# A change to a kernel

A Trainium2 kernel in raw Bass. Each change is traced through the code before it is run; then its result is given, and at the end why.

## The inputs

From the reference program:

~~~python
D_MODEL = 1024
BATCH = 1
SEQ = 1024
DEPTH = 2
GRID_W = 64
HEAD_DIM = 64
N_BRANCH = 4
BRANCH_W = 256
Q_BLOCK = 128
ROPE_THETA = 10000.0
EPS = 1e-6
NEG_INF = -1e30
MLA_HEADS = 4
MLA_Q_LORA = 256
MLA_KV_LORA = 128
MLA_NOPE = 64
MLA_ROPE = 32
MLA_V = 64
GQA_HEADS = 4
GQA_KV_HEADS = 2
DIL_PATTERNS = ((128, 1), (512, 4), (2048, 16))
DIL_GROUPS = 3
DIL_HEADS = 4
WIN_HEADS = 4
WIN_KV_HEADS = 2
WIN_HALF = 128
WIN_BLOCK = 128
T5_BUCKETS = 32
T5_MAX_DIST = 1024
T5_HEADS = DIL_GROUPS * DIL_HEADS + WIN_HEADS
IN_WIDTHS = (
    MLA_Q_LORA, MLA_KV_LORA, MLA_ROPE,
    GQA_HEADS * HEAD_DIM, GQA_KV_HEADS * HEAD_DIM, GQA_KV_HEADS * HEAD_DIM,
    DIL_GROUPS * DIL_HEADS * HEAD_DIM, DIL_GROUPS * DIL_HEADS * HEAD_DIM, DIL_GROUPS * DIL_HEADS * HEAD_DIM,
    WIN_HEADS * HEAD_DIM, WIN_KV_HEADS * HEAD_DIM, WIN_KV_HEADS * HEAD_DIM,
    N_BRANCH * BRANCH_W,
    N_BRANCH * D_MODEL,
)
IN_WIDTH = sum(IN_WIDTHS)
_drawn_inputs = setup_inputs
def setup_inputs(seed: int = 0) -> dict:
    key = jax.random.key(seed)
    ks = jax.random.split(key, 16)
    f32 = jnp.float32
    def nrm(k, shape, scale):
        return jax.random.normal(k, shape, f32) * scale
    def gain(k, shape):
        return 1.0 + 0.05 * jax.random.normal(k, shape, f32)
    return {
        "x": nrm(ks[0], (BATCH, SEQ, D_MODEL), 1.0),
        "norm_g": gain(ks[1], (DEPTH, D_MODEL)),
        "w_in": nrm(ks[2], (DEPTH, D_MODEL, IN_WIDTH), D_MODEL ** -0.5),
        "mla_q_norm_g": gain(ks[3], (DEPTH, MLA_Q_LORA)),
        "mla_kv_norm_g": gain(ks[4], (DEPTH, MLA_KV_LORA)),
        "w_mla_q_up": nrm(ks[5], (DEPTH, MLA_Q_LORA, MLA_HEADS * (MLA_NOPE + MLA_ROPE)), MLA_Q_LORA ** -0.5),
        "w_mla_kv_up": nrm(ks[6], (DEPTH, MLA_KV_LORA, MLA_HEADS * (MLA_NOPE + MLA_V)), MLA_KV_LORA ** -0.5),
        "gqa_q_norm_g": gain(ks[7], (DEPTH, HEAD_DIM)),
        "gqa_k_norm_g": gain(ks[8], (DEPTH, HEAD_DIM)),
        "win_sink": nrm(ks[9], (DEPTH, WIN_HEADS), 0.5),
        "t5_table": nrm(ks[10], (T5_BUCKETS, T5_HEADS), 0.2),
        "w_branch": nrm(ks[11], (DEPTH, N_BRANCH, BRANCH_W, D_MODEL), BRANCH_W ** -0.5),
        "w_out": nrm(ks[12], (DEPTH, D_MODEL, D_MODEL), D_MODEL ** -0.5),
        "final_norm_g": gain(ks[13], (D_MODEL,)),
    }
def setup_inputs(seed=0):
    import zlib
    import numpy as np
    out = dict(_drawn_inputs(seed))
    spreads = {}
    factors = {'norm_g': 6.371,
     'mla_q_norm_g': 8.0,
     'mla_kv_norm_g': 8.0,
     'gqa_q_norm_g': 8.0,
     'gqa_k_norm_g': 8.0,
     'win_sink': 8.0,
     't5_table': 4.069}
    for name, (base, spread) in spreads.items():
        noise = np.random.default_rng([zlib.crc32(name.encode()), seed]).standard_normal(out[name].shape)
        drawn = base * np.exp(spread * noise) if base else spread * noise
        out[name] = jnp.asarray(drawn.astype(out[name].dtype))
    for name, factor in factors.items():
        out[name] = (out[name] * factor).astype(out[name].dtype)
    return out
~~~

## The kernel

This version passes the check below. Parts that the changes do not touch are left out, as marked.

~~~python
from contextlib import ExitStack
import numpy as np
import concourse.bass as bass
from concourse import mybir
F32 = mybir.dt.float32
F32R = mybir.dt.float32r
ALU = mybir.AluOpType
ACT = mybir.ActivationFunctionType
AX = mybir.AxisListType
P = 128
S = 1024
D = 1024
DEPTH = 2
ST = S // P
KC = D // P
HALF = 512
NB = 4
BW = 256
BC = BW // P
HD = 64
HEADS = 4
EPS = 1e-6
MASKED = 1e30
NOPE, ROPE = 64, 32
QA = NOPE + ROPE
A_Q, A_KV, A_KR = 256, 128, 32
A_W = A_Q + A_KV + A_KR
# ... lines 28 to 42 left out
REC = HD + 2
SCALE_A = float(QA) ** -0.5
SCALE = float(HD) ** -0.5
WSLOT = KC + BC
# ... lines 47 to 80 left out
class Counts:
    def __init__(self):
        self.total = {}
    def inc(self, ins, sem, n=1):
        ins.then_inc(sem, n)
        self.total[sem] = self.total.get(sem, 0) + n
class Chain:
    def __init__(self, eng, sem, counts):
        self.eng, self.sem, self.counts, self.n = eng, sem, counts, 0
    def add(self, ins):
        self.counts.inc(ins, self.sem)
# ... lines 92 to 94 left out
def build(nc, x, norm_g, w_in, q_norm_g, kv_norm_g, w_q_up, w_kv_up, gqa_q_g, gqa_k_g, win_sink,
          t5_table, w_branch, w_out, final_g, c_onehot, c_mask, c_rope_a, c_rope_b, c_ident,
          out):
# ... lines 98 to 103 stand in the diff
        xres = nc.dram_tensor("xres", [S, D], F32, kind="Internal").ap()
        toep = nc.dram_tensor("toep", [T5_HEADS, P * TOEP], F32, kind="Internal").ap()
        dil_out = nc.dram_tensor("dil_out", [GROUPS, S, BC * 2 * REC], F32, kind="Internal").ap()
        xh = sb("xh", [P, KC, S], F32R)
# ... lines 108 to 111 left out
        aqT = acc[:, 0:4 * S].rearrange("p (h s) -> p h s", h=HEADS)
        akT = acc[:, 4 * S:8 * S].rearrange("p (h s) -> p h s", h=HEADS)
# ... lines 114 to 126 stand in the diff
        cqT = [gs[:, 0, :], att[:, 0:S]]
        ckT = [gs[:, 1, :], att[:, S:2 * S]]
        cv = [a.rearrange("p (t c) -> p t c", c=P) for a in (rows_buf[:, :], att[:, 2 * S:2 * S + 12 * P])]
        dil = att[:, 0:4 * GROUPS * HEADS * REC].rearrange("p (t g h f) -> p t g h f", t=4, g=GROUPS, h=HEADS)
# ... lines 131 to 137 stand in the diff
        sig_mid = wup[:, 0:2 * HALF].rearrange("p (b n) -> p b n", b=2)
        b_last = rows_buf[:, 0:6 * HD]
        yn = rows_buf[:, 6 * HD:6 * HD + 2 * BW].rearrange("p (b c) -> p b c", b=2)
# ... lines 141 to 146 stand in the diff
        sink = sb("sink", [P, HEADS])
        esink = sb("esink", [P, ST * HEADS])
        halfpow = sb("halfpow", [P, 64])
        stat = sb("stat", [P, 64])
        var = sb("var", [P, 64])
        rstd = sb("rstd", [P, 64])
        cst = sb("cst", [P, 4, 2, REC])
        U_MAX = 32
# ... lines 155 to 163 left out
        pt_flat = ptsb[:, :, :].rearrange("p b n -> p (b n)")
# ... lines 165 to 182 left out
        d_min = pt_flat[:, 0:16].rearrange("p (t h) -> p t h", t=4)
        d_rec = pt_flat[:, 16:32].rearrange("p (t h) -> p t h", t=4)
# ... lines 185 to 190 stand in the diff
        fin_x = att[:, D:3 * D].rearrange("p (b n) -> p b n", b=2)
        squares = att[:, 2 * S:4 * S].rearrange("p (b n) -> p b n", b=2)
        ps = ctx.enter_context(nc.psum_tensor("ps", [P, 8, HALF], F32))
# ... lines 194 to 199 stand in the diff
        table_spread = sem("table_spread")
        toep_made = sem("toep_made")
# ... lines 202 to 206 left out
        raw_in = [sem("raw_in0"), sem("raw_in1")]
# ... lines 208 to 211 left out
        x_in = [sem(f"x_in{t}") for t in range(ST)]
        bias_in = [sem(f"bias_in{g}") for g in range(4)]
# ... lines 214 to 223 left out
        tok_freed = sem("tok_freed")
# ... lines 225 to 228 left out
        t_ready = sem("t_ready")
        t_freed_dve = sem("t_freed_dve")
        t_freed_act = sem("t_freed_act")
        up_ready = sem("up_ready")
        up_freed = sem("up_freed")
        cq_set = sem("cq_set")
        rope_set = sem("rope_set")
        lg_ready = sem("lg_ready")
# ... lines 237 to 242 stand in the diff
        dil_stored = [sem(f"dil_stored{i}") for i in range(4)]
        dil_in = sem("dil_in")
# ... lines 245 to 252 left out
        out_added = sem("out_added")
        xres_stored = sem("xres_stored")
# ... lines 255 to 261 stand in the diff
            pv_done, o_freed_dve, o_freed_act, yn_set, dil_in, dil_diff, dil_exp, yh_set,
            yl_set, mg_ready, sig_set, mg_done, out_ready, out_added, xres_stored, dve_chain,
            act_chain, pool_chain]
        late_sems = raw_in + x_in + [w_hi, w_split, tok_used, xh_set, xl_set, out_ready, out_added, x_sq, var_set,
# ... lines 266 to 273 left out
        tiles = []
# ... lines 275 to 277 left out
        tgroups = []
        t_counts = {"dve": 0, "act": 0}
        def tgroup(who):
            t_counts[who] += 1
            tgroups.append((who, t_counts[who]))
            return len(tgroups) - 1
        def wait_tbank(eng, g):
            if g >= 2:
                who, n = tgroups[g - 2]
                eng.wait_ge(t_freed_dve if who == "dve" else t_freed_act, n)
        units = []
        o_counts = {"dve": 0, "act": 0}
        def unit(q, k, bias, chunks, who, **more):
            s = len(units)
            w = 2 if bias is None else 1
            ring, size = (2, S) if bias is None else (4, HALF if "sink" in more else 2 * P)
# ... lines 294 to 305 stand in the diff
            if n == 0:
                b["tok_tiles"] = [tile([(0, A_W, 0)], kk=kk) for kk in range(4)]
            def gate_tiles(n):
                return [tile([(GATE_OFF + n * BW + c * P, P, 0)]) for c in range(BC)]
            if n != 2:
                b["gate_tiles"] = gate_tiles(n)
            b["passes"] = []
            def merge_tiles(n):
                return [tile([(MERGE_OFF + n * D + c * P, P, 0)], branch=(n, c)) for c in range(KC)]
# ... lines 315 to 324 stand in the diff
                u0 = len(units)
                for st in range(ST):
                    for h in range(HEADS):
# ... lines 328 to 334 stand in the diff
                    L = S // r
                    table_g = bias_mid if g == 1 else biasb
                    for hp in range(2):
                        t = [tile([(C_OFF + w * C_W + g * BW + hp * P, P, 0)]) for w in (2, 0, 1)]
# ... lines 339 to 365 left out
                        b["passes"].append(dict(tiles=t, units=(u0, len(units)), g=g, hp=hp, windows=windows))
# ... lines 367 to 381 left out
                b["passes"].append(dict(tiles=t, units=(u0, len(units)), windows=[(0, P * j, P) for j in range(ST)]))
# ... lines 383 to 401 left out
        FILL_MMS = 3 * KC
# ... lines 403 to 411 left out
        def plan_units(u0, u1, y_by_tile, passes=()):
            y = []
            lt, lv, ly = lags(u0)
            for s in range(u0, u1 + ly):
# ... lines 416 to 428 stand in the diff
            if n == 0:
                b["prep"] = {}
                for s in range(ST + 3):
                    if s < ST:
                        b["prep"]["cq", s] = tgroup("dve")
                    if 0 <= s - 3:
                        b["prep"]["q", s - 3] = tgroup("act")
                        b["prep"]["k", s - 3] = tgroup("act")
            for p in b["passes"]:
                p["v_groups"] = []
                if n >= 2:
# ... lines 440 to 446 stand in the diff
                prep_next = [tgroup("act") for _ in range(ST)]
        branches[1]["prep"] = prep_next
        def act_groups_before(g):
            return max([n for who, n in tgroups[:g] if who == "act"], default=0)
# ... lines 451 to 484 left out
                    tile_used_at[t] = (tok_ready, ST * (i + 1)) if i < 2 else (out_ready, ST * (i - 1))
# ... lines 486 to 492 stand in the diff
        counts = Counts()
        block = ctx.enter_context(nc.Block())
        @block.sync
        def _(sp):
            sp.dma_start(ident[:, :], c_ident).then_inc(consts_in, 16)
# ... lines 498 to 510 left out
            with sp.Fori(0, DEPTH) as l:
# ... lines 512 to 562 left out
                sp.wait_ge(exp_done, c_u0)
                load_bias(0)
                load_bias(1)
                for i, p in enumerate(dil_passes):
                    if i == 4:
                        sp.wait_ge(exp_done, dil_passes[2]["units"][0])
                        load_bias(2)
                    for t in p["tiles"]:
# ... lines 571 to 577 left out
                sp.wait_ge(exp_done, c_u1)
# ... lines 579 to 596 left out
                sp.dma_start(out[0].rearrange("(t p) d -> t p d", p=P)[st], acc_x[:, st, :]).then_inc(out_stored, 16)
            sp.wait_ge(out_stored, 16 * ST)
# ... lines 599 to 604 stand in the diff
                if h >= 2:
                    pe.wait_ge(toep_masked, h - 1)
                pe.matmul(ps[:, h % 2, :], spread[:, h, :], onehot[:, kind * TOEP:(kind + 1) * TOEP],
                          start=True, stop=True).then_inc(toep_made, 1)
            with pe.Fori(0, DEPTH) as l:
                inc = counts.inc
                def split_product(dst, n, lhs, rhs, ks):
                    last = None
                    for i, k in enumerate(ks):
# ... lines 614 to 616 left out
                        last = pe.matmul(dst, al, bh, start=False, stop=i == len(ks) - 1)
# ... lines 618 to 664 left out
                def wait_operands(p):
                    pe.wait_ge(t_freed_act, tgroups[p["v_groups"][-1][0]][1])
# ... lines 667 to 721 left out
                def logits(s):
                    u = units[s]
                    for c in range(0, u["nk"], HALF):
                        w = min(HALF, u["nk"] - c)
                        ins = pe.matmul(u["logits"][:, c:c + w], u["q"], u["k"][:, c:c + w], start=True, stop=True)
                    inc(ins, lg_ready)
                def transposes(s):
                    pe.wait_ge(exp_done, s + 1)
                    for g, chunks in units[s]["groups"]:
                        wait_tbank(pe, g)
                        for i, (m, c0, _) in enumerate(chunks):
                            ins = pe.transpose(ps[0:m, 4 + g % 2, i * P:(i + 1) * P],
                                               units[s]["prob"][:, c0:c0 + m], ident[:, :])
                        inc(ins, t_ready)
                def values(s, u0):
                    nonlocal pg
                    u = units[s]
                    if s - 2 >= u0:
                        v = units[s - 2]
                        pe.wait_ge(o_freed_dve if v["who"] == "dve" else o_freed_act, v["o_count"])
                    n, total = 0, len(u["chunks"])
                    for g, chunks in u["groups"]:
# ... lines 744 to 754 stand in the diff
                        ins = pe.transpose(ps[:, 4 + g % 2, c * P:(c + 1) * P], y[:, c * P:(c + 1) * P], ident[:, :])
                    inc(ins, t_ready)
# ... lines 757 to 762 left out
                for b in branches:
                    n = b["n"]
                    p = b["passes"][0]
                    u0, u1 = b["span"]
                    f = b["gate_fill"]
                    if n == 0:
                        pe.wait_ge(tok_freed, ST)
# ... lines 770 to 776 left out
                        t = p["tiles"][0]
# ... lines 778 to 784 left out
                    for j, t in enumerate(p["tiles"]):
# ... lines 786 to 793 left out
                    if True:
                        if n == 0:
                            pe.wait_ge(upw_in, 32)
                            for s in range(ST + 3):
                                fills_part(b["gate_fill"], b["gate_tiles"], PREP_PART * s, PREP_PART * (s + 1))
                                if s < ST:
# ... lines 800 to 802 left out
                                    for j in range(3):
                                        ins = pe.transpose(ps[:, 4 + g % 2, j * P:(j + 1) * P],
                                                           araw[:, s, j * P:(j + 1) * P], ident[:, :])
                                    inc(ins, t_ready)
                                if 0 <= s - 1 < ST:
                                    i = s - 1
# ... lines 809 to 814 stand in the diff
                                    inc(pe.matmul(ps[:, 7, :], a_cqT[:, i % 2, 2, :], wkvup, start=True,
                                                  stop=True), up_ready)
                                if 0 <= s - 3:
                                    i = s - 3
                                    pe.wait_ge(rope_set, i + 1)
                                    for what, src in (("q", a_qn), ("k", a_kn)):
                                        g = b["prep"][what, i]
                                        wait_tbank(pe, g)
                                        for h in range(HEADS):
                                            ins = pe.transpose(ps[0:QA, 4 + g % 2, h * P:(h + 1) * P],
# ... lines 825 to 830 stand in the diff
                            pe.wait_ge(*fill_freed_at[p["fill_end"] - 1])
                        else:
# ... lines 833 to 842 stand in the diff
                                    wait_operands(b["passes"][k])
                                if s - 2 >= u0:
                                    pe.wait_ge(exp_done if units[s]["bias"] is None else nm_set, s - 1)
                                logits(s)
# ... lines 847 to 858 left out
                            if n == 3 and s < u1:
                                merge_part(15 * (s - u0), 15 * (s - u0 + 1))
                            if n != 2 and u0 <= s - ly < u1 and units[s - ly]["head"] == HEADS - 1:
# ... lines 862 to 868 stand in the diff
                        merged += 2 * KC
# ... lines 870 to 872 left out
                    pe.wait_ge(exp_done, b["passes"][-1]["units"][1])
                    last_y = b["y"][-1]
                    pe.wait_ge(t_freed_dve, tgroups[last_y][1])
                    pe.wait_ge(t_freed_act, act_groups_before(last_y))
# ... lines 877 to 882 stand in the diff
                            if merged % 16 >= 4:
# ... lines 884 to 891 left out
                        if n == 0 and i >= 4:
                            for st in (2 * (i - 4), 2 * (i - 4) + 1):
# ... lines 894 to 896 left out
                                for j in range(3):
                                    ins = pe.transpose(ps[:, 4 + g % 2, j * P:(j + 1) * P],
# ... lines 899 to 914 left out
        def _(act):
# ... lines 916 to 922 left out
            with act.Fori(0, DEPTH) as l:
                inc = counts.inc
                chain = Chain(act, act_chain, counts)
                def empty_group(g, dst, src, scale=1.0):
                    act.wait_ge(t_ready, g + 1)
# ... lines 928 to 938 left out
                def exps(s, u0):
                    u = units[s]
                    act.wait_ge(nm_set, s + 1)
                    dst = u["prob"][:, 0:u["nk"]]
                    if u["bias"] is None:
                        src = u["logits"]
                        if s - 2 >= u0:
                            act.wait_ge(t_ready, units[s - 2]["groups"][-1][0] + 1)
                    else:
                        src = dst
                    if u["who"] == "act":
                        slot = cst[:, (s - c_u0) // 2 % 4, u["e"], :]
                        bias, total = slot[:, HD:HD + 1], slot[:, HD + 1:HD + 2]
                    else:
                        bias, total = nm[:, s % U_MAX:s % U_MAX + 1], ssum[:, s % U_MAX:s % U_MAX + 1]
                    if u.get("sink"):
                        i = s - branches[3]["passes"][0]["units"][0]
                        chain.add(act.activation(esink[:, i:i + 1], sink[:, u["head"]:u["head"] + 1], ACT.Exp,
                                                 bias=bias))
                    inc(act.activation(dst, src, ACT.Exp, bias=bias, scale=-1.0, accum_out=total), exp_done)
                def dilated_out(s):
# ... lines 960 to 966 stand in the diff
                    act.wait_ge(exp_done, s + 1)
# ... lines 968 to 1015 left out
                def split_high(n):
                    act.wait_ge(t_freed_dve, tgroups[branches[n]["y"][-1]][1])
# ... lines 1018 to 1020 left out
                for b in branches:
# ... lines 1022 to 1028 left out
                    for j in range(2 * len(p["tiles"])):
# ... lines 1030 to 1033 left out
                    if True:
                        if n == 0:
                            for s in range(1, ST + 4):
# ... lines 1037 to 1039 left out
                                if s - 1 < ST:
                                    i = s - 1
                                    act.wait_ge(up_ready, i + 1)
                                    if i >= 2:
                                        act.wait_ge(t_ready, b["prep"]["k", i - 2] + 1)
                                    heads = ps[:, 7, :].rearrange("p (h c) -> p h c", h=HEADS)
                                    act.activation(a_qn[:, i % 2, 0:HEADS, :],
                                                   ps[:, 6, 0:HEADS * QA].rearrange("p (h c) -> p h c", h=HEADS),
                                                   ACT.Copy)
# ... lines 1049 to 1056 stand in the diff
                                        act.wait_ge(xres_stored, 16)
                                    for what, dst in (("q", aqT), ("k", akT)):
                                        g = b["prep"][what, i]
                                        empty_group(g, dst[0:QA, :, i * P:(i + 1) * P],
                                                    ps[0:QA, 4 + g % 2, :].rearrange("p (h t) -> p h t", h=HEADS),
# ... lines 1062 to 1068 stand in the diff
                                for j in range(2 * len(after["tiles"])):
                                    if i == emptied_in(j):
# ... lines 1071 to 1084 left out
                            if u0 <= s - lt < u1:
                                for g, chunks in units[s - lt]["groups"]:
                                    if tgroups[g][0] == "act":
                                        if pg >= 2:
                                            act.wait_ge(pv_done, pg_unit[pg - 2] + 1)
# ... lines 1090 to 1099 left out
                    if n == 0:
                        for st in range(ST):
                            act.wait_ge(tok_ready, ST + st + 1)
# ... lines 1103 to 1109 stand in the diff
                        merged += 1
                        if n == 0 and i % 2 and i // 2 >= 4:
# ... lines 1112 to 1129 left out
            for st in range(ST):
                if st >= 2:
                    act.wait_ge(fin_done, st - 1)
                act.activation(fin_x[:, st % 2, :], acc_x[:, st, :], ACT.Copy, scale=rstd[:, st:st + 1]).then_inc(fin_scaled, 1)
        @block.vector
# ... lines 1135 to 1140 stand in the diff
                kind = h // HEADS
                dve.wait_ge(toep_made, h + 1)
                if h >= 2:
                    dve.wait_ge(toep_stored[h % 2], 16 * (h // 2))
                dve.tensor_tensor(toep_sb[:, h % 2, :], ps[:, h % 2, :], maskrow[:, kind * TOEP:(kind + 1) * TOEP],
                                  ALU.add).then_inc(toep_masked, 1)
            dve.wait_ge(first_sq, ST)
            dve.tensor_scalar(var[:, 0:ST], stat[:, 0:ST], 1.0 / D, EPS, ALU.mult, ALU.add).then_inc(first_var, 1)
            with dve.Fori(0, DEPTH) as l:
# ... lines 1150 to 1182 left out
                def maxima(s, u0):
                    u = units[s]
                    dve.wait_ge(lg_ready, s + 1)
                    if u["who"] == "act":
                        i = (s - c_u0) // 2
                        if i >= 4:
                            dve.wait_ge(dil_stored[i % 4], 16 * (i // 4))
                        dst = cst[:, i % 4, u["e"], HD:HD + 1]
                    else:
                        dst = nm[:, s % U_MAX:s % U_MAX + 1]
                    if u["bias"] is None:
                        inc(dve.tensor_reduce(dst, u["logits"], AX.X, ALU.min), nm_set)
                        return
                    if s - u["ring"] >= u0:
                        dve.wait_ge(t_ready, units[s - u["ring"]]["groups"][-1][0] + 1)
                    nk = u["nk"]
                    ins = dve.tensor_tensor_reduce(u["prob"][:, 0:nk], u["logits"][:, 0:nk], u["bias"], 1.0, 3.0e38,
                                                   ALU.add, ALU.min, mx[:, s % U_MAX:s % U_MAX + 1] if u.get("sink") else dst)
                    if u.get("sink"):
                        step(ins)
                        inc(dve.tensor_tensor(dst, mx[:, s % U_MAX:s % U_MAX + 1], nsink[:, u["head"]:u["head"] + 1], ALU.min), nm_set)
                    else:
                        inc(ins, nm_set)
                def outputs(s):
                    u = units[s]
                    dve.wait_ge(exp_done, s + 1)
                    if u.get("sink"):
                        i = s - branches[3]["passes"][0]["units"][0]
                        step(dve.tensor_tensor(ssum[:, s % U_MAX:s % U_MAX + 1], ssum[:, s % U_MAX:s % U_MAX + 1], esink[:, i:i + 1], ALU.add))
# ... lines 1212 to 1218 stand in the diff
                    dve.wait_ge(t_ready, g + 1)
                    inc(dve.tensor_tensor(gs[:, :, toks],
                                          ps[:, 4 + g % 2, 0:BC * P].rearrange("p (c t) -> p c t", c=BC),
                                          gs[:, :, toks], ALU.mult), t_freed_dve)
                for st in range(ST):
                    dve.wait_ge(tok_freed, st + 1)
# ... lines 1225 to 1250 left out
                for b in branches:
# ... lines 1252 to 1255 left out
                    if n == 0:
# ... lines 1257 to 1262 left out
                        for s in range(ST + 4):
                            if s + 1 < ST:
                                scale_latents(s + 1)
                            if s < ST:
                                g = b["prep"]["cq", s]
                                dve.wait_ge(t_ready, g + 1)
# ... lines 1269 to 1277 left out
                            if 0 <= s - 2 < ST:
                                i = s - 2
                                q5 = a_qn[:, i % 2, :, :]
                                dve.wait_ge(up_freed, i + 1)
# ... lines 1282 to 1292 left out
                                inc(dve.tensor_tensor(
                                    a_kn[:, i % 2, :, NOPE:QA],
                                    a_cos[:, HEADS:, :].to_broadcast([P, HEADS, ROPE]),
# ... lines 1296 to 1308 stand in the diff
                                maxima(s, u0)
                            if u0 <= s - lv < u1 and n != 2:
                                outputs(s - lv)
                            if u0 <= s - lt < u1:
                                for g, chunks in units[s - lt]["groups"]:
                                    if tgroups[g][0] == "dve":
                                        if pg >= 2:
                                            dve.wait_ge(pv_done, pg_unit[pg - 2] + 1)
                                        dve.wait_ge(t_ready, g + 1)
                                        i = 0
                                        while i < len(chunks):
# ... lines 1320 to 1322 left out
                                            ins = dve.tensor_copy(ptsb[0:m, pg % 2, i * P:k * P],
# ... lines 1324 to 1368 left out
                    for c in range(BC):
                        dve.wait_ge(yh_set, BC * n + c + 1)
                        inc(dve.tensor_tensor(yl[:, c, :], gs[:, c, :], yh[:, c, :].bitcast(F32), ALU.subtract), yl_set)
# ... lines 1372 to 1377 stand in the diff
                            if c == 0:
                                dve.wait_ge(tok_freed, 2 * ST)
# ... lines 1380 to 1386 left out
                        if n == 0 and half == 0 and c >= 4:
                            for st in (2 * (c - 4), 2 * (c - 4) + 1):
                                def heads(a):
# ... lines 1390 to 1410 left out
                                if st >= 2:
                                    dve.wait_ge(t_ready, branches[1]["prep"][st - 2] + 1)
# ... lines 1413 to 1419 left out
                for o in range(2 * ST):
                    c, st = divmod(o, ST)
                    dst = acc_x[:, st, c * HALF:(c + 1) * HALF]
                    dve.wait_ge(x_in[st], 16)
# ... lines 1424 to 1435 left out
        def _(pool):
# ... lines 1437 to 1439 left out
            with pool.Fori(0, DEPTH) as l:
                inc = counts.inc
                def split(t):
                    source, parts, branch, kk = tiles[t]
                    w = sum(p[1] for p in parts)
                    pool.wait_ge(raw_in[t % 2], 16 * loads_by(t))
# ... lines 1446 to 1473 left out
                pool.wait_ge(x_in[ST - 1], 16)
                clear([s for s in layer_sems if s not in late_sems])
# ... lines 1476 to 1482 left out
def kernel(**inputs):
# ... lines 1484 to 1488 left out
    for name, a in given + list(shape_constants().items()):
        arrays[f"in_{name}_dram"] = a
        args.append(nc.dram_tensor(f"in_{name}_dram", a.shape, mybir.dt.from_np(a.dtype), kind="ExternalInput").ap())
    args.append(nc.dram_tensor("out_0_dram", (1, S, D), F32, kind="ExternalOutput").ap())
# ... lines 1493 to 1495 left out
~~~

## The check

Each version is built for the chip and then run in the instruction-level simulator with its race detector on. The run must end, and the outputs must be finite and agree with the reference within bounds. A version can fail by a data race, a semaphore race, a deadlock, NaN or inf, wrong values, a read of memory that it has not written, or a refusal by the build. The simulator fills memory that was never written with NaN and refuses most reads of bytes that still belong to an earlier tile.

## Change 1, to the kernel above

~~~diff
--- before.py
+++ after.py
@@ -98,6 +98,9 @@
     with ExitStack() as ctx:
         def sb(name, shape, dt=F32):
             return ctx.enter_context(nc.sbuf_tensor(name, shape, dt))
+        def lent(name, shape):
+            with nc.sbuf_tensor(name, shape, F32R) as t:
+                return t
         def sem(name):
             return ctx.enter_context(nc.semaphore(name))
         ctx.enter_context(nc.allow_non_contiguous_dma(reason="gains of one layer, by channel"))
@@ -114,13 +117,16 @@
         rows_buf = sb("rows_buf", [P, 12 * P])
         yh = sb("yh", [P, BC, S], F32R)
         yl = sb("yl", [P, BC, S], F32R)
+        pt_hi = yh[:, :, :].rearrange("p c s -> p (c s)").rearrange("p (j n) -> p j n", n=2 * P)
+        pt_lo = yl[:, :, :].rearrange("p c s -> p (c s)").rearrange("p (j n) -> p j n", n=2 * P)
         gs = sb("gs", [P, BC, S])
         wraw = sb("wraw", [P, 2, WSLOT, P])
         wh = sb("wh", [P, 2, WSLOT, P], F32R)
         wl = sb("wl", [P, 2, WSLOT, P], F32R)
+        att_split = lent("att_split", [P, 4096])
         att = sb("att", [P, 4096])
         bqkT = att[:, 0:3 * S].rearrange("p (c s) -> p c s", c=3)
-        araw = att[:, 0:ST * A_W].rearrange("p (t c) -> p t c", t=ST)
+        araw = att[:, 4096 - ST * A_W:].rearrange("p (t c) -> p t c", t=ST)
         bqT = att[:, 0:2 * S].rearrange("p (c s) -> p c s", c=2)
         bkT = att[:, 2 * S:3 * S]
         bv = att[:, 3 * S:4 * S].rearrange("p (t c) -> p t c", t=ST)
@@ -131,7 +137,11 @@
         biasb = sb("biasb", [P, HEADS, 3 * P])
         prob = sb("prob", [P, 2, S])
         ptsb = sb("ptsb", [P, 2, HALF])
+        wup_split = lent("wup_split", [P, 2 * HEADS * QA + HEADS * 2 * HD])
         wup = sb("wup", [P, 2 * HEADS * QA + HEADS * 2 * HD])
+        va = att_split[:, :].rearrange("p (t h c) -> p t h c", t=ST, h=HEADS)
+        vb_halves = [a.rearrange("p (t h c) -> p t h c", t=4, h=2) for a in (att_split[:, 3 * S:], wup_split[:, 0:S])]
+        vb = [vb_halves[st // 4][:, st % 4] for st in range(ST)]
         wqup = wup[:, 0:2 * HEADS * QA].rearrange("p (k c) -> p k c", k=2)
         wkvup = wup[:, 2 * HEADS * QA:]
         bias_mid = wup[:, 0:HEADS * 2 * P].rearrange("p (h c) -> p h c", h=HEADS)
@@ -141,6 +151,7 @@
         rope_a = sb("rope_a", [P, ST, 2, ROPE])
         rope_b = sb("rope_b", [P, ST, 2, HD])
         ident = sb("ident", [P, P])
+        fold = sb("fold", [P, HD])
         gcol = sb("gcol", [P, KC + 3])
         gqg = sb("gqg", [P, 2, HD])
         nsink = sb("nsink", [P, HEADS])
@@ -185,6 +196,7 @@
         d_arg, d_exp = pt_flat[:, 32:80], pt_flat[:, 80:128]
         d_arg4 = d_arg.rearrange("p (g t h) -> p g t h", g=GROUPS, t=4)
         d_exp4 = d_exp.rearrange("p (g t h) -> p g t h", g=GROUPS, t=4)
+        pair_out = pt_flat[:, 0:4 * P].rearrange("p (b n) -> p b n", b=2)
         xg = att[:, 0:2 * S].rearrange("p (b k t) -> p b k t", b=2, k=KC)
         sig = gs[:, :, :].rearrange("p c s -> p (c s)").rearrange("p (b n) -> p b n", b=4)
         fin_g = att[:, 0:D]
@@ -194,6 +206,7 @@
         consts_in = sem("consts_in")
         x_first = sem("x_first")
         halfpow_set = sem("halfpow_set")
+        fold_set = sem("fold_set")
         first_sq = sem("first_sq")
         first_var = sem("first_var")
         first_rstd = sem("first_rstd")
@@ -237,6 +250,10 @@
         nm_set = sem("nm_set")
         exp_done = sem("exp_done")
         pv_done = sem("pv_done")
+        v_rest = sem("v_rest")
+        pt_high = sem("pt_high")
+        pair_ready = sem("pair_ready")
+        pair_emptied = sem("pair_emptied")
         o_freed_dve = sem("o_freed_dve")
         o_freed_act = sem("o_freed_act")
         yn_set = sem("yn_set")
@@ -255,7 +272,7 @@
         dve_chain = sem("dve_chain")
         act_chain = sem("act_chain")
         pool_chain = sem("pool_chain")
-        layer_sems = raw_in + x_in + dil_stored + bias_in + [
+        layer_sems = raw_in + x_in + dil_stored + bias_in + [v_rest, pt_high, pair_ready, pair_emptied,
             w_hi, w_split, params_in, upw_in, x_sq, var_set, rstd_set, xn_set,
             xt_ready, xg_set, xh_set, xl_set, tok_used, tok_ready, tok_freed, fill_ready, fill_freed, silu_set, silu_done, t_ready,
             t_freed_dve, t_freed_act, up_ready, up_freed, cq_set, rope_set, lg_ready, nm_set, exp_done,
@@ -294,12 +311,16 @@
             u = dict(q=q, k=k, bias=bias, chunks=chunks, who=who, groups=[], ring=ring, nk=k.shape[1],
                      logits=ps[:, s % 2 * w:(s % 2 + 1) * w, :].rearrange("p b n -> p (b n)"),
                      prob=prob_flat[:, s % ring * size:(s % ring + 1) * size], **more)
+            u["o"] = ps[:, 6 + s % 2, 0:HD]
+            if bias is None:
+                u["product"] = ps[:, 6 + s // 2 % 2, 0:2 * P]
+                u["o"] = ps[:, 6 + s // 2 % 2, (s % 2 + 4) * HD:(s % 2 + 5) * HD]
             o_counts[who] += 1
             u["o_count"] = o_counts[who]
             units.append(u)
             return len(units) - 1
-        def plain_chunks(v, col):
-            return [(P, P * j, v[:, j, col:col + HD]) for j in range(ST)]
+        def plain_chunks(v):
+            return [(P, P * j, v(j)) for j in range(ST)]
         branches = []
         for n in range(NB):
             b = {"n": n}
@@ -315,10 +336,9 @@
             if n == 0:
                 t = []
                 u0 = len(units)
-                for st in range(ST):
-                    for h in range(HEADS):
-                        unit(aqT[0:QA, h, st * P:(st + 1) * P], akT[0:QA, h, :], None,
-                             plain_chunks(araw, h * HD), "dve", st=st, head=h)
+                for st, h, e in ((a, b, c) for a in range(0, ST, 2) for b in range(HEADS) for c in range(2)):
+                    unit(aqT[0:QA, h, (st + e) * P:(st + e + 1) * P], akT[0:QA, h, :], None,
+                         plain_chunks(lambda j: va[:, j, h, :]), "dve", st=st + e, head=h)
                 b["passes"].append(dict(tiles=t, units=(u0, len(units))))
             elif n == 1:
                 t = []
@@ -328,7 +348,7 @@
                         kv = h // 2
                         unit(bqT[kv * HD:(kv + 1) * HD, h % 2, st * P:(st + 1) * P],
                              bkT[kv * HD:(kv + 1) * HD, :], None,
-                             plain_chunks(bv, kv * HD), "dve", st=st, head=h)
+                             plain_chunks(lambda j: vb[j][:, kv, :]), "dve", st=st, head=h)
                 b["passes"].append(dict(tiles=t, units=(u0, len(units))))
             elif n == 2:
                 for g, r in enumerate(STRIDES):
@@ -416,13 +436,32 @@
                 if u0 <= s - lt < u1:
                     u = units[s - lt]
                     for i in range(0, len(u["chunks"]), 4):
-                        u["groups"].append((tgroup("act" if i else "dve"), u["chunks"][i:i + 4]))
+                        u["groups"].append((tgroup("dve"), u["chunks"][i:i + 4]))
                 if passes:
                     p, i = divmod(s - u0, 16)
                     if p + 1 < len(passes) and 0 <= i - V_STEP < len(passes[p + 1]["v_groups"]):
                         passes[p + 1]["v_groups"][i - V_STEP][0] = tgroup("act")
                 if y_by_tile and u0 <= s - ly < u1 and units[s - ly]["head"] == HEADS - 1:
                     y.append(tgroup("dve"))
+            return y
+        def dense_steps(b):
+            u0, u1 = b["span"]
+            tiles_at_once = 2 if b["n"] == 0 else 1
+            for s in range(u0, u1 + 4):
+                i = s - u0
+                transposed = s - 1 if u0 <= s - 1 < u1 else None
+                product = s - 2 if i >= 3 and i % 2 and s - 2 < u1 else None
+                folded = s - 3 if i >= 4 and i % 2 == 0 and s - 3 < u1 else None
+                tiles = tiles_at_once if i >= 7 and (i - 3) % (4 * tiles_at_once) == 0 else 0
+                last = (i - 3) // 4
+                yield s, s < u1, transposed, product, folded, range(last - tiles, last)
+        def plan_dense(b):
+            y = []
+            for _, _, transposed, _, _, tiles in dense_steps(b):
+                if transposed is not None:
+                    u = units[transposed]
+                    u["groups"] = [(tgroup("dve"), u["chunks"][i:i + 4]) for i in range(0, ST, 4)]
+                y += [tgroup("dve") for _ in tiles]
             return y
         for b in branches:
             n = b["n"]
@@ -440,7 +479,7 @@
                     plan_values(p)
             for v in b["passes"][0]["v_groups"]:
                 v[0] = tgroup("act")
-            b["y"] = plan_units(*b["span"], n != 2, b["passes"] if n == 2 else ())
+            b["y"] = plan_dense(b) if n < 2 else plan_units(*b["span"], n != 2, b["passes"] if n == 2 else ())
             if n == 2:
                 b["y"] = [tgroup("dve") for _ in range(ST)]
             if n == 0:
@@ -486,7 +525,7 @@
         DIL_PER_SLOT = len(branches[2]["passes"]) * 8 // 4
         c_u0 = branches[2]["passes"][0]["units"][0]
         c_u1 = branches[2]["passes"][-1]["units"][1]
-        pg_unit = [s for s, u in enumerate(units) for _ in u["groups"]]
+        pg_unit = [s for s, u in enumerate(units) if u["bias"] is not None for _ in u["groups"]]
         def loads_by(t):
             return sum(len(tiles[j][1]) + (tiles[j][2] is not None) for j in range(t % 2, t + 1, 2))
         x_tiles = xres.rearrange("(t p) d -> t p d", p=P)
@@ -599,6 +638,7 @@
         @block.tensor
         def _(pe):
             pe.wait_ge(consts_in, 16 * 6)
+            pe.wait_ge(fold_set, 1)
             for h in range(T5_HEADS):
                 kind = h // HEADS
                 pe.wait_ge(table_spread, 1)
@@ -744,11 +784,41 @@
                         who, count = tgroups[g]
                         pe.wait_ge(t_freed_dve if who == "dve" else t_freed_act, count)
                         for i, (m, _, v) in enumerate(chunks):
-                            ins = pe.matmul(ps[:, 6 + s % 2, 0:HD], ptsb[0:m, pg % 2, i * P:(i + 1) * P], v,
+                            ins = pe.matmul(u["o"], ptsb[0:m, pg % 2, i * P:(i + 1) * P], v,
                                             start=n == 0, stop=n == total - 1)
                             n += 1
                         pg += 1
                     inc(ins, pv_done)
+                def dense_attention(b):
+                    y = iter(b["y"])
+                    for s, begins, transposed, product, folded, tiles in dense_steps(b):
+                        if begins:
+                            if s - 2 >= b["span"][0]:
+                                pe.wait_ge(exp_done, s - 1)
+                            logits(s)
+                        if product is not None:
+                            u = units[product]
+                            if product - 4 >= b["span"][0]:
+                                pe.wait_ge(o_freed_dve, units[product - 4]["o_count"])
+                            pe.wait_ge(t_freed_dve, tgroups[u["groups"][-1][0]][1])
+                            for j, (_, _, v) in enumerate(u["chunks"]):
+                                pe.matmul(u["product"], v, pt_hi[:, j, :], start=j == 0, stop=False)
+                                ins = pe.matmul(u["product"], v, pt_lo[:, j, :], start=False, stop=j == ST - 1)
+                            inc(ins, pair_ready)
+                        if folded is not None:
+                            pair = (folded - 1) // 2
+                            pe.wait_ge(pair_emptied, pair + 1)
+                            for e in range(2):
+                                inc(pe.matmul(units[folded - 1 + e]["o"], pair_out[:, pair % 2, e * P:(e + 1) * P],
+                                              fold[:, :], start=True, stop=True), pv_done)
+                        if transposed is not None:
+                            transposes(transposed)
+                        for st in tiles:
+                            v = [u for u in units[:s - 3] if u["st"] == st][-1]
+                            pe.wait_ge(o_freed_dve, v["o_count"])
+                            y_transposes(next(y), yn[:, st % 2, :])
+                    for v in units[b["span"][1] - 2:b["span"][1]]:
+                        pe.wait_ge(o_freed_dve, v["o_count"])
                 def y_transposes(g, y):
                     wait_tbank(pe, g)
                     for c in range(BC):
@@ -809,6 +879,7 @@
                                     pe.wait_ge(t_freed_dve, tgroups[b["prep"]["cq", i]][1])
                                     if i >= 1:
                                         pe.wait_ge(up_freed, i)
+                                        pe.wait_ge(v_rest, i)
                                     for j in range(2):
                                         pe.matmul(ps[:, 6, 0:HEADS * QA], a_cqT[:, i % 2, j, :], wqup[:, j, :],
                                                   start=j == 0, stop=j == 1)
@@ -825,6 +896,7 @@
                                                                src[:, i % 2, h, :], ident[:, :])
                                         inc(ins, t_ready)
                             pe.wait_ge(up_freed, ST)
+                            pe.wait_ge(v_rest, ST)
                         if n < 2:
                             last = b["prep"]["k", ST - 1] if n == 0 else b["prep"][ST - 1]
                             pe.wait_ge(t_freed_act, tgroups[last][1])
@@ -833,10 +905,12 @@
                             wait_operands(p)
                             if n == 3:
                                 pe.wait_ge(yl_set, 3 * BC)
+                        if n < 2:
+                            dense_attention(b)
                         y = iter(b["y"])
                         ring = units[u0]["ring"]
                         lt, lv, ly = lags(u0)
-                        for s in range(u0, u1 + ly):
+                        for s in range(u0, u1 + ly if n > 1 else u0):
                             k, i = divmod(s - u0, 16)
                             if s < u1:
                                 if n == 2 and k and i == 0:
@@ -862,7 +936,7 @@
                                 v = units[s - ly]
                                 pe.wait_ge(o_freed_dve, v["o_count"])
                                 y_transposes(next(y), yn[:, v["st"] % 2, :])
-                        for v in units[u1 - 2:u1]:
+                        for v in units[u1 - 2:u1] if n > 1 else []:
                             pe.wait_ge(o_freed_dve if v["who"] == "dve" else o_freed_act, v["o_count"])
                     if n == 2:
                         pe.wait_ge(nm_set, u1)
@@ -877,6 +951,7 @@
                     if n == 0:
                         tok_product(branches[1]["tok_tiles"], 512, lambda kk, st: None, tok_ready)
                         pe.wait_ge(tok_freed, 2 * ST)
+                        pe.wait_ge(v_rest, 2 * ST)
                     for i, t in enumerate(b["merge_tiles"]):
                         pe.wait_ge(w_split, t + 1)
                         for half in range(2):
@@ -960,7 +1035,7 @@
                     u = units[s]
                     act.wait_ge(pv_done, s + 1)
                     i = (s - c_u0) // 2 % 4
-                    inc(act.activation(cst[:, i, u["e"], 0:HD], ps[:, 6 + s % 2, 0:HD], ACT.Copy), o_freed_act)
+                    inc(act.activation(cst[:, i, u["e"], 0:HD], u["o"], ACT.Copy), o_freed_act)
                     if u["e"] == 0:
                         return
                     act.wait_ge(o_freed_act, u["o_count"])
@@ -1049,8 +1124,7 @@
                                     act.activation(a_qn[:, i % 2, HEADS, NOPE:QA], araw[:, i, 3 * P:3 * P + ROPE],
                                                    ACT.Copy)
                                     act.activation(a_kn[:, i % 2, :, 0:NOPE], heads[:, :, 0:NOPE], ACT.Copy)
-                                    inc(act.activation(araw[:, i, 0:BW].rearrange("p (h c) -> p h c", h=HEADS),
-                                                       heads[:, :, NOPE:], ACT.Copy), up_freed)
+                                    inc(act.activation(va[:, i, :, 0:HD], heads[:, :, NOPE:], ACT.Copy), up_freed)
                                 if 0 <= s - 3 < ST:
                                     i = s - 3
                                     if i == 0:
@@ -1062,7 +1136,25 @@
                                                     -SCALE_A if what == "q" else 1.0)
                         u0, u1 = b["span"]
                         lt, lv, ly = lags(u0)
-                        for s in range(u0, u1 + lv):
+                        if n < 2:
+                            for s, begins, transposed, product, _, _ in dense_steps(b):
+                                if transposed is not None:
+                                    for i, (g, _) in enumerate(units[transposed]["groups"]):
+                                        act.wait_ge(t_ready, g + 1)
+                                        e = transposed % 2
+                                        inc(act.activation(pt_hi[:, 4 * i:4 * i + 4, e * P:(e + 1) * P],
+                                                           ps[:, 4 + g % 2, :].rearrange("p (j t) -> p j t", t=P),
+                                                           ACT.Copy), pt_high)
+                                if begins:
+                                    exps(s, u0)
+                                if product is not None:
+                                    pair = product // 2
+                                    act.wait_ge(pair_ready, pair + 1)
+                                    if pair >= 2:
+                                        act.wait_ge(pv_done, 2 * pair - 2)
+                                    inc(act.activation(pair_out[:, pair % 2, :], units[product]["product"], ACT.Copy),
+                                        pair_emptied)
+                        for s in range(u0, u1 + lv if n > 1 else u0):
                             k, i = divmod(s - u0, 16)
                             after = b["passes"][k + 1] if n == 2 and k + 1 < len(b["passes"]) else None
                             if after:
@@ -1103,7 +1195,8 @@
                             act.activation(b_rows[st][:, 0:BW].rearrange("p (b a c) -> p b a c", a=2, b=2),
                                            ps[:, st, 0:BW].rearrange("p (a b c) -> p b a c", a=2, b=2), ACT.Copy)
                             act.activation(b_rows[st][:, BW:], ps[:, st, BW:BW + P], ACT.Copy)
-                            inc(act.activation(bv[:, st, :], ps[:, st, BW + P:], ACT.Copy), tok_freed)
+                            inc(act.activation(vb[st][:, :, 0:HD], ps[:, st, BW + P:].rearrange("p (h c) -> p h c", h=2),
+                                               ACT.Copy), tok_freed)
                     act.wait_ge(yl_set, BC * (n + 1))
                     for i in range(2 * KC):
                         merge_gate(merged, merged % 4, sig[:, merged % 4, :], 4)
@@ -1135,6 +1228,7 @@
         def _(dve):
             dve.memset(halfpow[:, :], -0.5).then_inc(halfpow_set, 1)
             dve.wait_ge(consts_in, 16 * 6)
+            dve.tensor_tensor(fold[:, :], ident[:, 0:HD], ident[:, HD:2 * HD], ALU.add).then_inc(fold_set, 1)
             dve.tensor_scalar(spread, table.unsqueeze(2).to_broadcast([T5_BUCKETS, T5_HEADS, P]), -1.0, None,
                               ALU.mult).then_inc(table_spread, 1)
             for h in range(T5_HEADS):
@@ -1212,7 +1306,7 @@
                     step(dve.reciprocal(rs[:, s % U_MAX:s % U_MAX + 1], ssum[:, s % U_MAX:s % U_MAX + 1]))
                     dve.wait_ge(pv_done, s + 1)
                     h = u["head"]
-                    inc(dve.tensor_scalar(yn[:, u["st"] % 2, h * HD:(h + 1) * HD], ps[:, 6 + s % 2, 0:HD],
+                    inc(dve.tensor_scalar(yn[:, u["st"] % 2, h * HD:(h + 1) * HD], u["o"],
                                           rs[:, s % U_MAX:s % U_MAX + 1], None, ALU.mult), o_freed_dve)
                 def gated(g, st):
                     toks = slice(st * P, (st + 1) * P)
@@ -1296,13 +1390,38 @@
                                     a_sin[:, HEADS:, :].to_broadcast([P, HEADS, ROPE]), ALU.add), rope_set)
                                 chain.settle()
                                 dve.wait_ge(rope_set, i + 1)
+                            if 0 <= s - 1 < ST:
+                                i = s - 1
+                                dve.wait_ge(up_freed, i + 1)
+                                values = ps[:, 7, :].rearrange("p (h c) -> p h c", h=HEADS)[:, :, NOPE:]
+                                inc(dve.tensor_tensor(va[:, i, :, HD:], values, va[:, i, :, 0:HD].bitcast(F32),
+                                                      ALU.subtract), v_rest)
                     if True:
                         u0, u1 = b["span"]
                         if n == 3:
                             dve.wait_ge(bias_in[3], 16 * HEADS)
                         y = iter(b["y"])
                         lt, lv, ly = lags(u0)
-                        for s in range(u0, u1 + ly):
+                        highs = 2 * u0
+                        for s, begins, transposed, _, folded, tiles in dense_steps(b) if n < 2 else []:
+                            if begins:
+                                maxima(s, u0)
+                            if transposed is not None:
+                                for i, (g, _) in enumerate(units[transposed]["groups"]):
+                                    highs += 1
+                                    dve.wait_ge(pt_high, highs)
+                                    e = transposed % 2
+                                    where = slice(4 * i, 4 * i + 4), slice(e * P, (e + 1) * P)
+                                    inc(dve.tensor_tensor(pt_lo[:, where[0], where[1]],
+                                                          ps[:, 4 + g % 2, :].rearrange("p (j t) -> p j t", t=P),
+                                                          pt_hi[:, where[0], where[1]].bitcast(F32), ALU.subtract),
+                                        t_freed_dve)
+                            if folded is not None:
+                                outputs(folded - 1)
+                                outputs(folded)
+                            for st in tiles:
+                                gated(next(y), st)
+                        for s in range(u0, u1 + ly if n > 1 else u0):
                             if n == 2 and s < u1 and (s - u0) % 32 == 0:
                                 dve.wait_ge(bias_in[(s - u0) // 32], 16 * HEADS)
                             if s < u1:
@@ -1372,6 +1491,11 @@
                     if n == 2:
                         merged += 2 * KC
                         continue
+                    if n == 0:
+                        for st in range(ST):
+                            dve.wait_ge(tok_freed, ST + st + 1)
+                            inc(dve.tensor_tensor(vb[st][:, :, HD:], ps[:, st, BW + P:].rearrange("p (h c) -> p h c", h=2),
+                                                  vb[st][:, :, 0:HD].bitcast(F32), ALU.subtract), v_rest)
                     for i in range(2 * KC):
                         c, half = divmod(i, 2)
                         if n == 0 and half == 0 and c < 4:
~~~

### Trace

1. Hunks in order.
- `lent` opens an SBUF tensor and closes it at once. `att_split` and `wup_split` (F32R) are followed by `att` and `wup`.
- `pt_hi`/`pt_lo` view `yh`/`yl` as [P, 8, 256]. `araw` moves to column 768. `va`, `vb`, `fold` and `pair_out` (`pt_flat` 0:512) are new.
- Semaphores `fold_set`, `v_rest`, `pt_high`, `pair_ready`, `pair_emptied` are added, the last four in `layer_sems`.
- Dense units get `product` (bank 6 + pair%2, columns 0:256) and `o` (same bank, columns 256:320 or 320:384). Branch 0 goes by tile pairs.
- `dense_steps` and `plan_dense` are new; `pg_unit` skips dense units.
- PE gets `dense_attention` and `v_rest` waits. ACT writes `va`/`vb` highs, `pt_hi` and `pair_out`. DVE writes the lows, `fold` and `pt_lo`, and calls `outputs` in pairs.

2. Space and aliases. The lasting growth is `fold`, 256 bytes per partition. `att_split` has the size of `att` and `wup_split` that of `wup` (1280 columns), and each is closed just before its namesake is allocated, so the pairs coincide if the allocator is a stack. The placement of `va` over `araw` supposes exactly that.

3. Does `va` tile i destroy unread `araw`? `va` i is columns 512i to 512(i+1); `araw` t starts at 768+416t. Tile i+1 is safe when 512(i+1) <= 768+416(i+1), that is i+1 <= 8. For i=0 the end is 512, under 768. For i=3 the write 1536:2048 meets tile 3 from 2016; its transposes precede `up_ready` 4. For i=7 the write 3584:4096 covers all of tile 7, including the rope columns 4064:4096. ACT reads those in the earlier copy to `a_qn`, and DVE, whose low half of the last head covers them, first waits for the `up_freed` that ACT raises after that copy. This fits exactly.

4. The low half of V. DVE waits `up_freed, i + 1`, then reads bank 7 and the highs. PE's next product waits both `up_freed, i` and `v_rest, i`. DVE finishes tile i in its step i+1 and PE needs it in step i+2, so there is no cycle. For `vb`, DVE waits `tok_freed, ST + st + 1`, and PE waits `v_rest, 2 * ST` before the merges reuse the banks. `v_rest` reaches 8, then 16.

5. Does the bias load overwrite `vb[4..7]`, which lie in `wup` 0:1024 like `bias_mid`? SP waits only `exp_done, c_u0` (64), while product 63 comes after exponential 63. The SP lines before that wait, where branch 1's merge tiles may be loaded, are left out, and so is the body of `load_bias`. With two weight slots, loading those eight tiles first would put SP behind merge work on PE, after every product. `b_rows` is also left out. Nothing printed makes this a failure; it stays open.

6. Dense schedule for branch 0, u0=0, u1=32. Step 0: logits 0. Step 1: logits 1, transposes 0. Step 3: logits 3, product 1, transposes 2. Step 4: logits 4, fold of units 0 and 1, transposes 3. Step 11: tiles 0 and 1, after outputs 6 and 7 at step 10. Step 33: product 31. Step 34: fold 30 and 31. Step 35: tiles 6 and 7. Branch 1 has tile 0 at i=7 and tile 7 at i=35. The y groups are planned in the order in which PE makes them.

7. Is `pt_hi` overwritten under product 1? At step 3 PE issues that product before transposes 2, and ACT writes half e=0 only after `t_ready` of those transposes. TensorE matmuls complete in program order by the Trainium skill's TensorE page. DVE's `pt_lo` follows `pt_high`. In the middle, product 17 at step 19 precedes transposes 18 likewise. `split_high` follows the last y group, so `yh` is free by then.

8. `pair_out` and a deadlock check. ACT for pair p waits `pv_done` 2p-2: pair 2 waits 2, the folds of pair 0. PE's fold waits `pair_emptied` p+1, raised one step earlier. Product 5 waits for unit 1's `o_freed_dve`, raised in DVE step 4 before PE step 7. In branch 1 pair 16 waits for 30 and the counts continue. The `yn` slots are rewritten at step 12, after DVE has waited for both y groups in step 11. No cycle appears.

9. Operands. Products are F32R against F32R, [128 keys,128] by [128,256]; folds are F32 against F32, and `fold` stacks two identities, so high and low V rows add. DVE subtractions have one PSUM input. `fold_set` orders the first read. Values look right. `pg` starts at 0 with branch 2, matching the filtered `pg_unit`.

10. Bank sharing. Formerly units 0 and 1 wrote `o` in banks 6 and 7. Now both of a pair's outputs share one bank:
`for e in range(2): inc(pe.matmul(units[folded - 1 + e]["o"], ...), pv_done)`.
DVE calls `outputs(folded - 1)`, which waits `dve.wait_ge(pv_done, s + 1)`, met by the first fold alone. Can DVE read bank 6 + pair%2 while the second fold writes it? The Trainium skill's PSUM page says a TensorE write and a VectorE read in one bank and quadrant collide even at disjoint columns.

11. Ordinary steps are covered. At step 4 DVE first handles `transposed` = 3, waiting `pt_high`; ACT raises it after `t_ready` of transposes that PE issues behind both folds. In-order completion then places both folds before `outputs(0)`. Step 18 is covered through transposes 17, and step 32, folding 28 and 29, through transposes 31.

12. The last pair is different. At step 34 `transposed` would be 33, outside u1=32, so it is None, and `begins` is false. DVE goes to `outputs(30)`; its reciprocal depends only on `exp_done`, and its PSUM read waits `pv_done` >= 31. PE raises 31 with fold e=0 and at once issues fold e=1 into bank 7 (pair 15), columns 320:384, with no wait between. DVE reads bank 7, columns 256:320. No edge orders that read with the second fold; only `outputs(31)` waits for 32. Branch 1 repeats it with pair 31, units 62 and 63, at i=34.

13. Other readers of the bank are ordered: ACT's read of `product` precedes the folds through `pair_emptied`, and the next product there waits for the pair's second `o_freed_dve`. Only the tail fold is exposed.

14. The forecast is a data race by PSUM bank conflict at the final pair of branch 0, met before the open question of step 5. The bytes are disjoint, so values may stay right, and a pass remains possible if the tool sees no overlap.

Verdict before the run: it fails with a data race (chance of passing: 44 in 100).

### Result

The version failed with a data race.

~~~text
PsumBankConflict: PSUM bank conflict (core 0): DVE READ(ps) and the earlier PE WRITE(ps) both use PSUM bank 7, partitions 0-31, and nothing orders them: the earlier instruction is PE instruction #1100 and engine DVE is only synchronized with PE instructions through #1099.
Prior Instruction I-2250 :  PE Matmult out=[dt.float32@ps_set+3904:[[4096, 128], [1, 64]]] in=[dt.float32@fold_set:[[64, 128], [1, 64]], dt.float32@ptsb_set+384:[[1024, 128], [1, 128]]] start_tensor_calc=True stop_tensor_calc=True tile_size=(128, 128) tile_position=(0, 0)  update:S[pv_done]++1
Current Instruction I-11102 : DVE TensorScalarPtr wait:S[pv_done]>=31 out=[dt.float32@rows_buf_set+576:[[1536, 128], [1, 64]]] in=[dt.float32@ps_set+3840:[[4096, 128], [1, 64]], dt.float32@rs_set+30:[[32, 128], [1, 1]]] op0=AluOpType.mult reverse0=False op1=AluOpType.bypass reverse1=False apply_transpose=False is_tensor_scalar_addr=False is_scalar_tensor_tensor=False is_tensor_tensor_scan=False negate_second_output=False  update:S[o_freed_dve]++1
~~~

## Trying a fix

Step 12 of the trace found this fault. The later instruction is `outputs(30)`: it waits `pv_done` >= 31 and reads `ps` at 3840, bank 7, column 256. The unordered PE write #1100, at 3904, is the second fold of pair 15. The repair is to make DVE wait for both folds before the pair's first read.

~~~diff
--- before.py
+++ after.py
@@ -1418,4 +1418,5 @@
                                         t_freed_dve)
                             if folded is not None:
+                                dve.wait_ge(pv_done, folded + 1)
                                 outputs(folded - 1)
                                 outputs(folded)
~~~

With `folded` = 31 the wait asks for 32, so both folds of pair 15 come before either read; branch 1's last pair, with `folded` = 63, asks for 64. The second fold waits on nothing from this DVE step, so no cycle arises, and later increments follow the counted ones on PE. The remaining risk lies in places the run has not reached, above all `bias_mid` over `vb` from step 5, where the left-out loads likely give the order. Chance of passing: 77 in 100.

The patched version passed the check.

The run confirms that the added wait orders both folds before the first read in each branch's last pair; the patched version was not run on a chip. It cures the fault and keeps the shared bank. It gives up an overlap: in those drain steps the first unit's `reciprocal`, which needs no fold, now also waits for both. Raising the `pv_done` wait inside `outputs` to the count of the pair's second unit, for the dense units alone, would keep that overlap. The forecast's `bias_mid` remark guessed at left-out lines.

## Why change 1 failed

The deciding rule is in the message and in the Trainium skill's PSUM page: a TensorE write and a VectorE read in one bank and quadrant collide even at disjoint columns. Before the change, neighbouring units had separate banks, `6 + s % 2`, so a wait for the unit's own count was enough. By that page a run on a chip would be spoiled when the two overlap in time, with status 1004 and mostly wrong read data (not run).

The trace in hindsight. Step 12 decided the case, and step 11 explains why the message names the last pair of branch 0 and no earlier one. The offsets of step 3 and the schedule of step 6 hold when recounted. Step 2 rested on an assumed stack allocator, and step 5 on left-out SP lines and the body of `load_bias`. The patched version keeps both arrangements, so its pass settles those doubts for the check, not for a chip. The repeat of the fault at units 62 and 63 follows from the same code, but the failing version stopped at unit 30; the repair covers it too.

To carry over. When a change packs two separately signalled matmul results into one PSUM bank, check that each read by another engine is ordered with every matmul write to that bank in the same quadrant: either the read waits for the write, or the write waits for the read. Look above all at drain steps, where the transposes that gave the order in mid-loop have ended.
